# A change to a kernel

A Trainium2 kernel in Tile for eight cores. Each change is traced through the code before it is run; then its result is given, and at the end why.

## The inputs

From the reference program:

~~~python
D_MODEL = 1024
BATCH = 1
SEQ = 512
DEPTH = 2
GRID_W = 64
CTX_LEN = 256
N_MIXERS = 2
N_A_LAYERS = (DEPTH + N_MIXERS - 1) // N_MIXERS
N_B_LAYERS = DEPTH // N_MIXERS
DN_ALPHA = (2.0 * DEPTH) ** 0.25
DN_BETA = (8.0 * DEPTH) ** -0.25
LN_EPS = 1e-5
CHUNK = 128
ROWS_PER_CHUNK = CHUNK // GRID_W
A_WIDTH = D_MODEL
A_HEADS = 8
A_GROUP = A_WIDTH // A_HEADS
GLA_HEADS = 4
GLA_DK = D_MODEL // 2 // GLA_HEADS
GLA_DV = D_MODEL // GLA_HEADS
GLA_QK = GLA_HEADS * GLA_DK
GLA_V = GLA_HEADS * GLA_DV
GLA_GATE_RANK = 16
GLA_TAU = 16.0
GLA_CHUNK = 64
GLA_IN = 2 * GLA_QK + 2 * GLA_V + 2 * GLA_GATE_RANK
PEER_HEADS = 8
PEER_NKEYS = 128
PEER_EXPERTS = PEER_NKEYS * PEER_NKEYS
PEER_QDIM = 128
PEER_HALF = PEER_QDIM // 2
PEER_TOPK = 16
PEER_BLOCK = 128
kernel_name = "hybrid_chunkmlp_gla_peer_prefix_dit"
_drawn_inputs = setup_float32
def setup_float32(seed: int = 0) -> dict:
    key = jax.random.key(0)
    ks = jax.random.split(key, 24)
    f32 = jnp.float32
    def nrm(k, shape, s):
        return jax.random.normal(k, shape, f32) * s
    d = D_MODEL
    return {
        "x": nrm(ks[0], (BATCH, SEQ, d), 1.0),
        "c": nrm(ks[1], (BATCH, d), 1.0),
        "ctx": nrm(ks[2], (BATCH, CTX_LEN, d), 1.0),
        "c_ctx": nrm(ks[3], (d,), 1.0),
        "w_mod": nrm(ks[4], (DEPTH, d, 6 * d), 0.5 * d ** -0.5),
        "b_mod": nrm(ks[5], (DEPTH, 6 * d), 0.01),
        "ln_g": 1.0 + nrm(ks[6], (DEPTH, 2, d), 0.01),
        "ln_b": nrm(ks[7], (DEPTH, 2, d), 0.01),
        "a_w_in": nrm(ks[8], (N_A_LAYERS, d, 2 * A_WIDTH), d ** -0.5),
        "a_norm_g": 1.0 + nrm(ks[9], (N_A_LAYERS, A_WIDTH), 0.01),
        "a_norm_b": nrm(ks[10], (N_A_LAYERS, A_WIDTH), 0.01),
        "a_w_s": nrm(ks[11], (N_A_LAYERS, A_HEADS, CHUNK, CHUNK), CHUNK ** -0.5),
        "a_b_s": 1.0 + nrm(ks[12], (N_A_LAYERS, A_HEADS, CHUNK), 0.01),
        "a_w_out": nrm(ks[13], (N_A_LAYERS, A_WIDTH, d), DN_BETA * A_WIDTH ** -0.5),
        "b_w_in": nrm(ks[14], (N_B_LAYERS, d, GLA_IN), d ** -0.5),
        "b_w_gate": nrm(ks[15], (N_B_LAYERS, 2, GLA_GATE_RANK, GLA_QK), GLA_GATE_RANK ** -0.5),
        "b_gate_bias": nrm(ks[16], (N_B_LAYERS, 2, GLA_QK), 0.01),
        "b_gn_g": 1.0 + nrm(ks[17], (N_B_LAYERS, GLA_V), 0.01),
        "b_w_out": nrm(ks[18], (N_B_LAYERS, GLA_V, d), DN_BETA * GLA_V ** -0.5),
        "p_w_q": nrm(ks[19], (DEPTH, d, PEER_HEADS * PEER_QDIM), d ** -0.5),
        "p_keys": nrm(ks[20], (DEPTH, 2, PEER_NKEYS, PEER_HALF), PEER_HALF ** -0.5),
        "p_u": nrm(ks[21], (DEPTH, PEER_EXPERTS, d), d ** -0.5),
        "p_v": nrm(ks[22], (DEPTH, PEER_EXPERTS, d), DN_BETA),
    }
def setup_float32(seed=0):
    import zlib
    import numpy as np
    out = dict(_drawn_inputs(seed))
    spreads = {}
    factors = {'ctx': 6.189,
     'c_ctx': 8.0,
     'b_mod': 4.544,
     'a_norm_g': 37.309,
     'a_norm_b': 40.541,
     'a_b_s': 42.475,
     'b_w_gate': 3.952,
     'b_gate_bias': 8.0,
     'b_gn_g': 64.0}
    for name, (base, spread) in spreads.items():
        noise = np.random.default_rng([zlib.crc32(name.encode()), seed]).standard_normal(out[name].shape)
        drawn = base * np.exp(spread * noise) if base else spread * noise
        out[name] = __import__('jax').numpy.asarray(drawn.astype(out[name].dtype))
    for name, factor in factors.items():
        out[name] = (out[name] * factor).astype(out[name].dtype)
    return out
def setup_inputs():
    return {k: jnp.asarray(v).astype(jnp.bfloat16) for k, v in setup_float32(0).items()}
~~~

## The kernel

This version passes the check below. Parts that the changes do not touch are left out, as marked.

~~~python
import math
from concourse import mybir, bass
AF = mybir.ActivationFunctionType
OP = mybir.AluOpType
BF = mybir.dt.bfloat16
F32 = mybir.dt.float32
I32 = mybir.dt.int32
U16 = mybir.dt.uint16
GROUPS = [list(range(8))]
ALPHA = 4.0 ** 0.25
EPS = 1e-5
ALL8 = ("core_a", "core_b", "hbm")
# ... lines 13 to 25 left out
class K:
    def __init__(self, tc, ins, outs):
        self.tc, self.nc, self.ins, self.out = tc, tc.nc, ins, outs[0]
    def xchg(self, out, in_, stream=None, **kw):
        with self.tc.collective(replica_groups=GROUPS, shared_outs=[out], sems=1, stream=stream) as cc:
# ... lines 31 to 33 left out
    def xreduce(self, out, in_, pattern, stream=None):
        with self.tc.collective(replica_groups=GROUPS, shared_outs=[out], shared_ins=[in_], sems=1, stream=stream) as cc:
            (recv,) = cc.sems
            inc = cc.remote_dma_broadcast_einops(out, in_, remote_sem=recv, reduce=pattern, op=OP.add)
            cc.wait_inc(recv, inc, acquire=[out], acquire_for_writing=[in_])
    def bk(self):
# ... lines 40 to 45 stand in the diff
        nc, cp = self.nc, self.cp
        ii = tp.tile([128, 128], I32, name="ii")
        nc.gpsimd.iota(ii[:], [[1, 128]], base=0, channel_multiplier=0)
        pi = cp.tile([128, 1], I32, name="pi")
# ... lines 50 to 52 left out
        pf = cp.tile([128, 1], F32, name="pf")
        nc.vector.tensor_copy(pf[:], pi[:])
        self.idf = cp.tile([128, 128], F32, name="idf")
        nc.vector.tensor_scalar(self.idf[:], iof[:], pf[:], None, OP.is_equal)
        self.idb = cp.tile([128, 128], BF, name="idb")
        nc.vector.tensor_copy(self.idb[:], self.idf[:])
        yield
        self.ik = cp.tile([128, 2, 128], I32, name="ik")
        nc.vector.tensor_copy(self.ik[:], ii[:].unsqueeze(1).to_broadcast([128, 2, 128]))
# ... lines 62 to 65 left out
        self.gmask = cp.tile([128, 2, 128], F32, name="gmask")
        nc.vector.tensor_scalar(self.gmask[:, 0, :], iof[:], pf[:], None, OP.is_ge)
        nc.vector.tensor_scalar(self.gmask[:, 1, :], iof[:], pf[:], None, OP.is_le)
        nc.vector.tensor_mul(self.gmask[:], self.gmask[:], same[:].unsqueeze(1).to_broadcast([128, 2, 128]))
        self.csel = cp.tile([128, 2], F32, name="csel")
        nc.vector.tensor_copy(self.csel[:, 1:2], jc[:])
        nc.vector.tensor_scalar(self.csel[:, 0:1], jc[:], -1.0, 1.0, OP.mult, OP.add)
        self.gmex = cp.tile([128, 2, 128], F32, name="gmex")
        nc.vector.tensor_tensor(self.gmex[:], same[:].unsqueeze(1).to_broadcast([128, 2, 128]), self.gmask[:], OP.subtract)
        self.io8 = cp.tile([128, 128, 8], BF, name="io8")
        nc.vector.tensor_copy(self.io8[:], ii[:].unsqueeze(2).to_broadcast([128, 128, 8]))
        self.ones = cp.tile([128, 128], BF, name="ones")
        nc.vector.memset(self.ones[:], 1.0)
        self.inv256 = cp.tile([128, 128], BF, name="inv256")
# ... lines 80 to 88 stand in the diff
        nc, cp, ins = self.nc, self.cp, self.ins
        rows = cp.tile([28, 128], BF, name="crows")
        nc.sync.dma_start(out=rows[0:8, :], in_=ins["c"][:, :].rearrange("o (k p) -> (o k) p", p=128))
        nc.sync.dma_start(out=rows[8:16, :], in_=ins["c_ctx"][:].rearrange("(k p) -> k p", p=128))
        nc.sync.dma_start(out=rows[16:28, :], in_=ins["b_mod"][:, :].rearrange("l (i p) -> (l i) p", p=128))
        return rows
    def vectors(self, rows):
        nc, cp, ins = self.nc, self.cp, self.ins
        ps = self.sm(BF)
        nc.tensor.transpose(ps[:, 0:28], rows[:], self.idb[0:28, 0:28])
        self.bm = cp.tile([128, 12], F32, name="bm")
        nc.vector.tensor_copy(self.bm[:], ps[:, 16:28])
        sc = cp.tile([128, 8, 2], F32, name="sc")
        nc.scalar.activation(sc[:].rearrange("p k g -> p g k"), ps[:, 0:16].rearrange("p (g k) -> p g k", g=2), AF.Silu)
        self.sc4 = cp.tile([128, 8, 4], BF, name="sc4")
        nc.vector.tensor_copy(self.sc4[:, :, 0:2], sc[:])
        nc.vector.tensor_sub(self.sc4[:, :, 2:4], sc[:], self.sc4[:, :, 0:2])
    def vectors2_load(self):
        nc, cp, ins = self.nc, self.cp, self.ins
        rows = cp.tile([67, 128], BF, name="vrows")
# ... lines 109 to 114 left out
    def vectors2(self, rows):
        nc, cp = self.nc, self.cp
        ps = self.sm(BF)
# ... lines 118 to 122 left out
    def mod_load(self, l, gate=None):
# ... lines 124 to 129 left out
    def mod_layer(self, l, wm):
        nc = self.nc
        pm = self.modp.tile([128, 6, 4], F32, name=f"pm{l}")
        for kh in range(2):
# ... lines 134 to 137 left out
            pv = ps[:, 0:24].rearrange("p (i g) -> p i g", g=4)
# ... lines 139 to 149 left out
    def mod_row(self, col, spans, t):
        nc = self.nc
        cb = self.rowp.tile([128, 8, 128], F32, name="cb", tag="cb", bufs=2)
        for g, a, b in spans:
            nc.vector.tensor_copy(cb[:, :, a:b], col[:, :, g:g + 1].to_broadcast([128, 8, b - a]))
        T = spans[-1][2]
        def go():
            for j in range(2):
                ps = self.sm()
                for k in range(4):
                    nc.tensor.matmul(ps[0:T, k * 128:(k + 1) * 128], lhsT=cb[:, j * 4 + k, 0:T], rhs=self.idf[:], start=True, stop=True)
                nc.scalar.copy(t[:, j * 512:(j + 1) * 512], ps[0:T, :])
        return t, go
    def gb(self, l, j, sh, s, name):
        nc = self.nc
        G = self.cp.tile([128, 8, 2], F32, name=name + "G")
        B = self.cp.tile([128, 8, 2], F32, name=name + "B")
        g = self.lng(l, j).unsqueeze(2).to_broadcast([128, 8, 2])
        b = self.lnb(l, j).unsqueeze(2).to_broadcast([128, 8, 2])
        nc.vector.scalar_tensor_tensor(G[:], s, 1.0, g, OP.add, OP.mult)
# ... lines 170 to 189 stand in the diff
    def fill(self, n=16):
# ... lines 191 to 196 stand in the diff
        nc.sync.dma_start(out=kn[:], in_=self.ins["p_keys"][l].rearrange("h k d -> k h d"))
        return kn
    def load_keys(self, l):
        nc = self.nc
        kn = self.kn[l]
        ps = self.sm(BF)
        nc.tensor.transpose(ps[:, 0:128], kn[:].rearrange("p a b -> p (a b)"), self.idb[:])
        if l == 1:
            kb = self.cp.tile([128, 128], BF, name="kb1")
            nc.vector.tensor_copy(kb[:], ps[:, 0:128])
            return kb
        kb = self.cp.tile([128, 256], BF, name=f"kb{l}")
# ... lines 209 to 212 left out
    def rstd(self, out, var, tp, nm):
        v = self.nc.vector
        shp = list(out.shape)
        a = tp.tile(shp, F32, name=nm + "a")
        t = tp.tile(shp, F32, name=nm + "t")
        z = tp.tile(shp, F32, name=nm + "z")
        v.tensor_scalar(a[:], var, EPS, 256.0, OP.add, OP.mult)
        v.tensor_scalar(z[:].bitcast(I32), a[:].bitcast(I32), 1, None, OP.logical_shift_right)
        v.tensor_scalar(z[:].bitcast(I32), z[:].bitcast(I32), -1.0, float(0x5f3759df), OP.mult, OP.add)
        for c, o in ((3.0, z[:]), (12.0, out)):
            if shp[1] == 1:
                v.scalar_tensor_tensor(t[:], z[:], a[:], z[:], OP.mult, OP.mult)
            else:
# ... lines 226 to 232 stand in the diff
            st = self.st[r0:r1]
        else:
            st = self.lnp.tile([96, 2, 6], F32, name="st" + sfx)[r0:r1]
            for j in range(2):
                nc.vector.bn_stats(st[:, j, :], y[r0:r1, j * 512:(j + 1) * 512])
# ... lines 238 to 252 stand in the diff
    def load_lr(self, l, j, T):
        nc = self.nc
        lr = self.lnp.tile([96, 2, 1024], BF, name="lr")
        nc.sync.dma_start(out=lr[0:T, 0, :], in_=self.ins["ln_g"][l, j:j + 1, :].partition_broadcast(T))
        nc.sync.dma_start(out=lr[0:T, 1, :], in_=self.ins["ln_b"][l, j:j + 1, :].partition_broadcast(T))
# ... lines 258 to 263 left out
    def to_hT(self, n, r0, r1, G, B, hi, lo, h32):
        nc = self.nc
        T = r1 - r0
# ... lines 267 to 286 left out
    def chunk_mlp(self, pool, rows, con):
        nc, ins = self.nc, self.ins
# ... lines 289 to 304 left out
        psr = self.sm()
        nc.tensor.matmul(psr[:, 0:128], lhsT=self.ones[:], rhs=wsT[:], start=True, stop=True)
        cst = pool.tile([128, 128], F32, name="cst")
        nc.vector.tensor_scalar(cst[:], psr[:, 0:128], self.vc[:, 65:66], None, OP.mult)
        mr = self.mr0 = self.mod_layer(0, self.wm0)
        mo = self.mo[0:1, 0, 0:1]
        self.after(xn[0:1, 4, 0:1], mo)
        nc.sync.dma_start(out=xn[:, 4:6], in_=ins["ctx"][0].rearrange("(t p) d -> p t d", p=128))
        self.after(wiu[0:1, 0, 0:1], mo)
        nc.sync.dma_start(out=wiu[:], in_=wi_src(0))
        bsb = pool.tile([128, 128], BF, name="bsb")
        self.after(bsb[0:1, 0:1], mo)
        nc.sync.dma_start(out=bsb[:], in_=ins["a_b_s"][0, 0:1, :].partition_broadcast(128))
        xo = self.modp.tile([96, 1024], BF, name="xo")
# ... lines 319 to 327 stand in the diff
            for k in range(8):
                nc.tensor.transpose(ps[:, k * 128:(k + 1) * 128], xn[:, t, k * 128:(k + 1) * 128], self.idb[:])
            eng = nc.scalar.copy if t % 2 else nc.vector.tensor_copy
# ... lines 331 to 335 left out
        nc.vector.tensor_scalar(s1[:], s, 1.0, None, OP.add)
        wsp = self.tabp.tile([128, 4, 8, 256], BF, name="wq", tag="wq", bufs=1)
        whi = [wsp[:, 0], wsp[:, 1]]
        wlo = [wsp[:, 2], wsp[:, 3]]
        w_in = {0: wiu, 128: wiv}
        bcs = lambda g: s1[:, :, g:g + 1].to_broadcast([128, 8, 128])
        def w32(c0, g, act):
            w = pool.tile([128, 8, 128], F32, name="w32", tag="w32", bufs=2)
            if act:
                for k in range(8):
                    nc.scalar.mul(w[:, k, :], w_in[c0][:, k, :], s1[:, k, g:g + 1])
# ... lines 347 to 358 stand in the diff
        hi(128, 1)
        vg = pool.tile([128, 6, 128], F32, name="vg")
        stt = pool.tile([128, 6, 6], F32, name="stt")
        pv = {}
        def vmm(t, w):
            g = 0 if t < 4 else 1
            if w is whi:
                pv[t] = self.bk() if t < 4 else self.sm()
            for k in range(8):
                nc.tensor.matmul(pv[t][:, 0:128], lhsT=xT[:, k, t * 128:(t + 1) * 128], rhs=w[g][:, k, 128:256], start=w is whi and k == 0, stop=False)
        for t in range(4):
            vmm(t, whi)
        psv = self.sm()
# ... lines 372 to 379 stand in the diff
        for t in range(6):
            if t == 4:
                for c in range(4, 6):
# ... lines 383 to 399 stand in the diff
        hi(0, 1)
        bu = pool.tile([128, 4], F32, name="bu")
        nc.vector.tensor_copy(bu[:], psc[:, 0:4])
        bus = pool.tile([128, 2], F32, name="bus")
        nc.vector.tensor_add(bus[:], bu[:, 0:2], bu[:, 2:4])
        lo(0, 1, w32(0, 1, True), nc.vector)
        self.g1[0], go = self.mod_row(mr[:, 2], ((0, 0, 64), (1, 64, 96)), self.modp.tile([96, 1024], F32, name="g1_0"))
        nc.vector.tensor_add(cst[:], cst[:], bsb[:])
        ug = pool.tile([128, 768], F32, name="ug")
        for g, (a, b) in enumerate(((0, 512), (512, 768))):
            ps = self.sm()
            for k in range(8):
                nc.tensor.matmul(ps[:, 0:b - a], lhsT=whi[g][:, k, 0:128], rhs=xT[:, k, a:b], start=k == 0, stop=False)
            for k in range(8):
                nc.tensor.matmul(ps[:, 0:b - a], lhsT=wlo[g][:, k, 0:128], rhs=xT[:, k, a:b], start=False, stop=k == 7)
            nc.scalar.activation(ug[:, a:b], ps[:, 0:b - a], AF.Gelu_apprx_tanh, bias=bus[:, g:g + 1])
        go()
        mv = pool.tile([128, 6, 2], F32, name="mv6")
        for t in range(6):
            nc.vector.bn_aggr(mv[:, t, :], str_[:, :, t * 6:(t + 1) * 6])
        rs = pool.tile([128, 6], F32, name="rs6")
# ... lines 421 to 424 left out
        for t2 in range(0, 8, 2):
# ... lines 426 to 430 left out
            if t2 > 0:
                tp = slice(t2 - 2, t2)
                nc.vector.tensor_sub(vlo[:, tp], vn[:, tp], vhi[:, tp])
        us = pool.tile([128, 768], F32, name="us", tag="w32", bufs=2)
        for a, b in ((0, 4), (4, 6)):
# ... lines 436 to 441 left out
            uv = us[:, a * 128:b * 128]
            nc.vector.scalar_tensor_tensor(uv.rearrange("p (t c) -> p t c", c=128), ps[:, 0:n * 128].rearrange("p (t c) -> p t c", c=128),
                                           self.vc[:, 64:65], cst[:].unsqueeze(1).to_broadcast([128, n, 128]), OP.mult, OP.add)
            nc.vector.tensor_mul(uv, uv, ug[:, a * 128:b * 128])
        uss = pool.tile([128, 8, 2, 96], BF, name="uss")
        for o, w, a in ((0, 64, 0), (64, 32, 512)):
# ... lines 448 to 454 stand in the diff
        self.g2[0] = [r[0] for r in rows]
        self.kb = [self.load_keys(0), self.load_keys(1)]
# ... lines 457 to 470 stand in the diff
        y = self.lnp.tile([96, 1024], F32, name="y")
        self.st = self.lnp.tile([96, 2, 6], F32, name="st")
        for j in range(2):
            cs = slice(j * 512, j * 512 + 512)
            nc.vector.tensor_mul(y[0:T, cs], pss[j][0:T, :], g1[:, cs])
            nc.vector.scalar_tensor_tensor(y[0:T, cs], x[0:T, cs], ALPHA, y[0:T, cs], OP.mult, OP.add)
            nc.vector.bn_stats(self.st[0:T, j, :], y[0:T, cs])
# ... lines 478 to 481 left out
    def rows1(self):
        mr = self.mr1
        self.g1[1], go1 = self.mod_row(mr[:, 2], ((0, 0, 64),), self.cp.tile([64, 1024], BF, name="g1_1"))
        t, go2 = self.mod_row(mr[:, 5], ((0, 0, 128),), self.cp.tile([128, 1024], BF, name="g2_1"))
        self.g2[1] = [t]
        return go1, go2
    def load_v(self, l, gate):
        V = self.tabp.tile([128, 16, 1024], BF, name="V", tag="V", bufs=1)
        for q in range(4):
            self.after(V[0:1, q * 4, 0:1], gate)
            self.nc.sync.dma_start(out=V[:, q * 4:(q + 1) * 4, :], in_=self.ins["p_v"][l, q * 512:(q + 1) * 512, :].rearrange("(e p) d -> p e d", p=128))
        return V
    def peer(self, l, n, lr, T, pool, wp):
        nc, ins = self.nc, self.ins
        hl = pool.tile([128, 2, 8, T], BF, name="hhl", tag="P", bufs=2)
        h32 = pool.tile([128, 8, T], F32, name="h32", tag="P", bufs=2)
        hi, lo = hl[:, 0], hl[:, 1]
        self.to_hT(n, 0, T, *self.GB2[l], hi, lo, h32[:])
        he = self.cp.tile([128, 8, 8 * T], BF, name="he", tag="he", bufs=1)
# ... lines 501 to 507 stand in the diff
        qhl = pool.tile([128, 2, 2, 4 * T], BF, name="qhl", tag="Wr", bufs=2)
        qhi, qlo = qhl[:, 0], qhl[:, 1]
        for b in range(2):
            for h in range(b * 4, b * 4 + 4):
                o = psq[b][:, (h % 4) * T:(h % 4) * T + T]
                for k in range(8):
                    w = self.wq[:, k, h * 128:(h + 1) * 128]
                    nc.tensor.matmul(o, lhsT=w, rhs=hi[:, k, :], start=k == 0, stop=False)
# ... lines 516 to 518 left out
        UT = self.UT
        G = pool.tile([128, 16, 8, T], BF, name="G")
        left = list(range(16))
        def mm1(n):
            for et in left[:n]:
                self.fill(1)
                ps = [self.bk() for _ in range(2 if T == 96 else 1)]
                for k in range(8):
                    w = UT[:, et, k, :]
                    if T == 96:
                        for hf in range(2):
                            nc.tensor.matmul(ps[hf][:, 0:384], lhsT=w, rhs=he[:, 4 * hf:4 * hf + 4, k * T:(k + 1) * T],
                                             start=k == 0, stop=k == 7)
                    else:
                        nc.tensor.matmul(ps[0][:], lhsT=w, rhs=he[:, :, k * T:(k + 1) * T], start=k == 0, stop=k == 7)
                if T == 96:
                    for hf in range(2):
                        nc.scalar.activation(G[:, et, hf * 4:hf * 4 + 4].rearrange("p r t -> p (r t)"), ps[hf][:, 0:384], AF.Gelu_apprx_tanh)
                else:
                    nc.scalar.activation(G[:, et].rearrange("p r t -> p (r t)"), ps[0][:], AF.Gelu_apprx_tanh)
            del left[:n]
        if l == 0:
            Q, H = T, 8
# ... lines 542 to 555 left out
        else:
            Q, H = 128, 4
# ... lines 558 to 582 left out
        cs = wp.tile([Q, H, 50], F32, name="cs")
# ... lines 584 to 610 left out
        nc.vector.tensor_reduce(Z[:], e16[:], mybir.AxisListType.X, OP.add)
        nc.vector.reciprocal(Z[:], Z[:])
        wb = wp.tile([Q, H, 50], BF, name="wb")
        nc.vector.tensor_tensor(wb[:], ec[:], Z[:].unsqueeze(2).to_broadcast([Q, H, 50]), OP.mult)
        wbi = wp.tile([Q, H, 50], I32, name="wbi")
# ... lines 616 to 621 left out
        p16i = p16[:].bitcast(I32).rearrange("p h k -> p (h k)")
        un = wp.tile([Q, 3, H * 16], I32, name="msk", tag="msk")
        nc.vector.tensor_scalar(un[:, 0], p16i, 22, 127, OP.logical_shift_right, OP.bitwise_and)
        nc.vector.tensor_scalar(un[:, 1], p16i, 15, 127, OP.logical_shift_right, OP.bitwise_and)
        nc.vector.tensor_scalar(un[:, 2], p16i, 0x7FFF, None, OP.bitwise_and)
# ... lines 627 to 633 stand in the diff
                nc.tensor.transpose(pst[:, i * 128:i * 128 + T], ub[:, i, :], self.idb[0:T, 0:T])
            else:
                for hh in range(2):
                    pr = slice(hh * 64, hh * 64 + 64)
                    nc.tensor.transpose(pst[pr, i * 128:i * 128 + T], ub[pr, i, :], self.idb[pr, pr])
# ... lines 639 to 642 left out
        wr4 = self.tabp.tile([128, 4, 8, 256], BF, name="wq", tag="wq", bufs=1)
        Wr = {g: wr4[:, g] for g in range(4)}
        for g in order:
            if g >= 4:
                w = pool.tile([128, 8, 256], BF, name="Wr", tag="Wr", bufs=2)
                Wr[g] = w[:]
            Ws = wp.tile([128, 8, 16, 16], BF, name="Ws", tag="Ws", bufs=2)
            for t8 in range(2):
                t0 = g * 16 + t8 * 8
                A = wp.tile([128, 128, 8], BF, name="A", tag="A", bufs=2)
                B = wp.tile([128, 128, 8], BF, name="B", tag="B", bufs=2)
                bc = lambda i: tl[:, i, t0:t0 + 8].unsqueeze(1).to_broadcast([128, 128, 8])
                nc.vector.tensor_tensor(B[:], self.io8[:], bc(1), OP.is_equal)
                nc.vector.tensor_tensor(A[:], self.io8[:], bc(0), OP.is_equal)
                nc.vector.tensor_tensor(A[:], A[:], bc(2), OP.mult)
                for t4 in range(2):
                    ps = self.sm()
                    for tt in range(4):
                        nc.tensor.matmul(ps[:, tt * 128:(tt + 1) * 128], lhsT=B[:, :, t4 * 4 + tt], rhs=A[:, :, t4 * 4 + tt], start=True, stop=True)
                    q = t8 * 8 + t4 * 4
                    nc.scalar.copy(Ws[:].rearrange("p s i t -> p (s i) t")[:, :, q:q + 4], ps[:].rearrange("p (t i) -> p i t", t=4))
            self.xchg(Wr[g], Ws[:].rearrange("p s i t -> p s (i t)"), rearrange="R p S f -> S p R f")
            mm1(1)
        self.Pq = {}
        mm1(len(left) - 1)
# ... lines 668 to 673 stand in the diff
        v = self.nc.vector
        for i in range(0, len(rows), 4):
            part = rows[i:i + 4]
            tmp = wp.tile([Q, 4, 128], F32, name="tk", tag="tk", bufs=1)
            for o, x in part:
                v.max(o[:, 0:8], x)
            for q, (o, x) in enumerate(part):
                v.match_replace(tmp[:, q, 0:n], o[:, 0:8], x, low)
            for q, (o, x) in enumerate(part):
                v.max(o[:, 8:16], tmp[:, q, 0:n])
    def start_P(self, g, G, Wr, pool, e0, e1):
        if g not in self.Pq:
            self.Pq[g] = pool.tile([128, 16, 8, 16], BF, name="P", tag="P", bufs=2)
        self.nc.vector.tensor_mul(self.Pq[g][:, e0:e1], G[:, e0:e1, :, g * 16:(g + 1) * 16], Wr[g][:, :, e0 * 16:e1 * 16].rearrange("p r (i t) -> p i r t", t=16))
    def values(self, l, gs, G, Wr, red, V, pool, nxt):
        nc = self.nc
        for q, g in enumerate(gs):
            P = self.Pq[g]
            n = gs[q + 1] if q + 1 < len(gs) else nxt
            pt = pool.tile([128, 1024], BF, name="pt", tag="pt", bufs=2)
            for j in range(2):
                cs = slice(j * 512, j * 512 + 512)
                ps = self.bk()
                for e in range(16):
                    nc.tensor.matmul(ps[:], lhsT=P[:, e].rearrange("p r t -> p (r t)"),
                                     rhs=V[:, e, cs], start=e == 0, stop=e == 15)
# ... lines 700 to 706 stand in the diff
        nc.gpsimd.memset(wg[:, :, 512:576], 0.0)
        w = ins["b_w_in"][0]
        for o, c, n in ((128, self.head * 128 + 512, 128), (256, self.pid * 128 + 1024, 128), (0, self.head * 128, 128),
                        (384, self.pid * 128 + 2048, 128)):
# ... lines 711 to 715 left out
        for d in range(2):
            nc.sync.dma_start(out=self.wgate[32 * d:32 * d + 16, d * 128:(d + 1) * 128], in_=ins["b_w_gate"][0, d, :, bass.ds(self.head * 128, 128)])
            nc.sync.dma_start(out=self.wgate[48:49, d * 128:(d + 1) * 128], in_=ins["b_gate_bias"][0, d:d + 1, bass.ds(self.head * 128, 128)])
        self.gnh = gp.tile([128, 1], F32, name="gnh")
        nc.gpsimd.tensor_scalar(self.gnh[:], self.vc[:, 66:67], 0.5, None, OP.mult)
    def gla_front(self, n, r0, r1, he, hi, stream):
        self.to_hT(n, r0, r1, *self.GB1, hi, None, None)
        self.xchg(he, hi.rearrange("p k t -> p (k t)"), stream=stream, repeat="R p f -> S p R f")
    def proj(self, o, M, c0, rhs):
        for k in range(8):
            self.nc.tensor.matmul(o, lhsT=self.wg[:, k, c0:c0 + M], rhs=rhs(k), start=k == 0, stop=k == 7)
# ... lines 727 to 730 left out
        ps = self.sm()
# ... lines 732 to 747 left out
        ps = self.sm()
# ... lines 749 to 755 left out
        ps = self.sm(BF)
# ... lines 757 to 759 left out
    def gla_ctx(self, he, gp):
# ... lines 761 to 764 left out
        ps = self.sm()
# ... lines 766 to 768 left out
        ps = self.sm()
# ... lines 770 to 775 left out
        ps = self.sm()
# ... lines 777 to 779 left out
        E = gp.tile([128, 2, 256], F32, name="Ec")
# ... lines 781 to 788 left out
        self.S = [gp.tile([128, 128], F32, name=f"S{d}") for d in range(2)]
        for i in range(4):
            for d in range(2):
                c = i if d == 0 else 3 - i
                pr = slice((c % 2) * 64, (c % 2) * 64 + 64)
                ps = self.sm()
                nc.tensor.matmul(ps[:, 0:128], lhsT=ket[pr, d * 2 + c // 2, :], rhs=vt[pr, c // 2, :], start=True, stop=True)
                if i == 0:
                    nc.vector.tensor_copy(self.S[d][:], ps[:, 0:128])
                else:
                    nc.vector.scalar_tensor_tensor(self.S[d][:], self.S[d][:], dec[:, d, c:c + 1], ps[:, 0:128], OP.mult, OP.add)
    def gla(self, he, xres, wo, pool):
# ... lines 801 to 807 stand in the diff
        self.proj(psk[:], 128, 128, rhs)
        nc.vector.tensor_copy(kf[:], psk[:])
        pb = [self.bk(), self.bk()]
        kin = pool.tile([128, 2, 512], BF, name="kin")
# ... lines 812 to 817 left out
        dec, decx = self.decays(512, sp, pool, "l")
        psv = self.sm()
        self.proj(psv[:], 128, 256, rhs)
        vT = pool.tile([128, 512], BF, name="vT")
# ... lines 822 to 827 stand in the diff
            E2.append(pool.tile([128, 512], F32, name="E", tag="E", bufs=4))
            nc.scalar.activation(E2[d][:], pb[d][:], AF.Exp, scale=1.0 / 16)
            if d == 0:
                decx()
        nc.scalar.copy(vT[:], psv[:])
        nc.scalar.mul(qf[:], psq[:], 128.0 ** -0.5)
        for d in range(2):
            nc.vector.tensor_mul(kin[:, d], kf[:], E2[d][:])
            nc.vector.tensor_tensor(ken[:, d].rearrange("p (n c) -> p n c", c=64), kin[:, d].rearrange("p (n c) -> p n c", c=64),
                                    dec[:, d].unsqueeze(2).to_broadcast([128, 8, 64]), OP.mult)
        for d in range(2):
            E1.append(pool.tile([128, 512], F32, name="E", tag="E", bufs=4))
            nc.scalar.activation(E1[d][:], pb[d][:], AF.Exp, scale=-1.0 / 16)
            nc.gpsimd.tensor_mul(qin[:, d], qf[:], E1[d][:])
# ... lines 842 to 849 stand in the diff
        KV = {}
        def kv(i, d):
            c = i if d == 0 else 7 - i
            KV[d] = self.sm()
            pr = slice((c % 2) * 64, (c % 2) * 64 + 64)
            nc.tensor.matmul(KV[d][:, 0:128], lhsT=ket[pr, d, c // 2, :], rhs=vt[pr, c // 2, :], start=True, stop=True)
        at = [None] * 4
        def att(m):
            ts = slice(m * 128, (m + 1) * 128)
# ... lines 859 to 861 left out
            at[m] = pool.tile([128, 2, 128], BF, name="at", tag="at", bufs=4)
            nc.vector.tensor_tensor(at[m][:], ps[:, 0:256].rearrange("p (d c) -> p d c", d=2), self.gmask[:], OP.mult)
        nc.scalar.activation(th[:], psr[:, 0:512], AF.Tanh, scale=0.5)
        for i in range(8):
# ... lines 866 to 868 left out
            for d in range(2):
                c = i if d == 0 else 7 - i
                S = self.S[d]
                nc.scalar.copy(Sb[:, d, c], S[:])
                if i < 7:
                    nc.vector.scalar_tensor_tensor(S[:], S[:], dec[:, d, c:c + 1], KV[d][:, 0:128], OP.mult, OP.add)
            if i % 2 == 0:
                att(i // 2)
        nc.vector.scalar_tensor_tensor(th[:], th[:], 1.0, psr[:, 0:512], OP.add, OP.mult)
        nc.scalar.activation(snd[:, :, 1, :], th[:].rearrange("p (s t) -> p s t", t=64), AF.Copy, scale=self.gnh[:])
        pso = self.bk()
        for m in range(4):
            ts = slice(m * 128, (m + 1) * 128)
            for d in range(2):
                nc.tensor.matmul(pso[:, ts], lhsT=vt[:, m, :], rhs=at[m][:, d], start=d == 0, stop=False)
            for d in range(2):
                for cc in range(2):
                    c = 2 * m + cc
                    cs = slice(c * 64, (c + 1) * 64)
                    nc.tensor.matmul(pso[:, cs], lhsT=Sb[:, d, c], rhs=qin[:, d, cs], start=False, stop=d == 1 and cc == 1)
# ... lines 889 to 894 stand in the diff
        psm = self.sm()
        for f in range(2):
            nc.tensor.matmul(psm[:, 0:256], lhsT=self.inv256[:], rhs=ov[:, :, f, :], start=f == 0, stop=f == 1)
        oc = pool.tile([128, 4, 2, 64], F32, name="oc")
        mub = psm[:, 0:256].rearrange("p (h t) -> p h t", t=64).unsqueeze(2).to_broadcast([128, 4, 2, 64])
        nc.vector.tensor_tensor(oc[:], ov, mub, OP.subtract)
        sq = pool.tile([128, 4, 2, 64], BF, name="sq")
        nc.scalar.activation(sq[:], oc[:], AF.Square)
        psv = self.sm()
        for f in range(2):
# ... lines 905 to 911 stand in the diff
        for j in range(2):
# ... lines 913 to 919 stand in the diff
        self.after(self.wq[0:1, 0, 0:1], gate)
        self.nc.sync.dma_start(out=self.wq[:], in_=self.ins["p_w_q"][l].rearrange("(k p) d -> p k d", p=128))
    def run(self):
        tc, nc, ins = self.tc, self.nc, self.ins
        self.pid = nc.sync.partition_id()
        self.head = nc.sync.snap(self.pid // 2)
        self.g1, self.g2 = [None, None], [None, None]
        def stage(name, side=None):
# ... lines 928 to 933 stand in the diff
                tc.sbuf_pool(name="tabp", bufs=1) as self.tabp, \
                tc.psum_pool(name="psb", bufs=4) as self.psb, tc.psum_pool(name="pss", bufs=4) as self.pss:
            newy = lambda: self.lnp.tile([96, 1024], F32, name="y")
            newn = lambda: self.lnp.tile([96, 1024], F32, name="n")
            self.modp, pool = stage("modp", "right"), stage("mlp")
            self.rowp = self.modp
            rows = self.vector_load()
# ... lines 941 to 943 left out
            y = self.chunk_mlp(pool, rows, con)
            n = newn()
            self.ln_core(y, n, 0, 96, have=True)
# ... lines 947 to 949 left out
            wp, pool = stage("wp0", "right"), stage("peer0")
            G, Wr, red, V = self.peer(0, n, lr, 96, pool, wp)
            wp.release()
# ... lines 953 to 963 stand in the diff
            self.gla_front(n, 64, 96, hec, gp.tile([128, 8, 32], BF, name="hic")[:], "ctx")
            self.values(0, [2], G, Wr, red, V, pool, 3)
            more = self.gla_ctx(hec, gp)
            next(more)
            self.values(0, [3], G, Wr, red, V, pool, None)
# ... lines 969 to 989 stand in the diff
            lr = self.load_lr(1, 0, 64)
            pool.release()
            gp.release()
            wp, pool = stage("wp1", "right"), stage("peer1")
            G, Wr, red, V = self.peer(1, n, lr, 64, pool, wp)
# ... lines 995 to 1007 stand in the diff
            pool.release()
            wp.release()
def kernel(tc, ins, outs):
    K(tc, ins, outs).run()
~~~

## The check

Each version is built for the chip and then run in the instruction-level simulator with its race detector on. The run must end, and the outputs must be finite and agree with the reference within bounds. A version can fail by a data race, a semaphore race, a deadlock, NaN or inf, wrong values, a read of memory that it has not written, or a refusal by the build. The simulator fills memory that was never written with NaN and refuses most reads of bytes that still belong to an earlier tile. Tile gives a tile its slot at its first write; tiles of one tag take their slots in the order in which the code first writes them, while other ready work may be reordered; a deadlock over slots is found when the kernel is built.

## Change 1, to the kernel above

~~~diff
--- before.py
+++ after.py
@@ -40,6 +40,8 @@
         return self.psb.tile([128, 512], F32, name="bk", tag="bk")
     def sm(self, dt=F32):
         return self.pss.tile([128, 512 if dt == F32 else 1024], dt, name="sm", tag="sm")
+    def table(self, f):
+        self.nc.scalar.activation(self.tdum[0:1, :], self.epst[0:1, :], f)
     def after(self, dst, src):
         self.nc.gpsimd.tensor_copy(dst, src)
     def consts(self, tp):
@@ -80,9 +82,10 @@
         nc.vector.memset(self.inv256[:], 1.0 / 256.0)
         self.epst = cp.tile([128, 1], F32, name="epst")
         nc.vector.memset(self.epst[:], EPS)
+        self.tdum = cp.tile([128, 1], F32, name="tdum")
         par = cp.tile([4, 1], I32, name="par")
         nc.vector.tensor_scalar(par[:], pi[0:4, :], 1, None, OP.bitwise_and)
-        self.sel = cp.tile([4, 2], F32, name="sel")
+        self.sel = cp.tile([4, 2], BF, name="sel")
         nc.vector.tensor_copy(self.sel[:, 1:2], par[:])
         nc.vector.tensor_scalar(self.sel[:, 0:1], self.sel[:, 1:2], -1.0, 1.0, OP.mult, OP.add)
     def vector_load(self):
@@ -170,20 +173,29 @@
         nc.vector.scalar_tensor_tensor(B[:], s, 1.0, b, OP.add, OP.mult)
         nc.vector.tensor_add(B[:], B[:], sh)
         return G, B
-    def load_ut(self, l, gate=None):
+    def load_ut(self, l, gate=None, extra=None, e0=0, ne=0, egate=None):
         nc = self.nc
         UT = self.tabp.tile([128, 16, 8, 128], BF, name="UT", tag="UT", bufs=1)
-        box = []
+        box, ring = {}, []
+        self.box = box
+        def load(us, et):
+            nc.sync.dma_start(out=us, in_=self.ins["p_u"][l, et * 128:(et + 2) * 128, :].rearrange("(a p) d -> p a d", p=128))
+        for i, et in enumerate(range(e0, e0 + ne, 2)):
+            us = extra[:, 2 * i:2 * i + 2, :]
+            self.after(us[0:1, 0, 0:1], egate)
+            load(us, et)
+            box[et] = us
         def unit(et):
-            if et % 2 == 0:
+            if et % 2 == 0 and et not in box:
                 us = self.tabp.tile([128, 2, 1024], BF, name="ust", tag="ust", bufs=2)
-                if gate is not None and et < 4:
+                ring.append(et)
+                if gate is not None and len(ring) <= 2:
                     self.after(us[0:1, 0, 0:1], gate)
-                nc.sync.dma_start(out=us[:], in_=self.ins["p_u"][l, et * 128:(et + 2) * 128, :].rearrange("(a p) d -> p a d", p=128))
-                box.append(us)
+                load(us[:], et)
+                box[et] = us
             ps = self.sm(BF)
             for k in range(8):
-                nc.tensor.transpose(ps[:, k * 128:(k + 1) * 128], box[-1][:, et % 2, k * 128:(k + 1) * 128], self.idb[:])
+                nc.tensor.transpose(ps[:, k * 128:(k + 1) * 128], box[et - et % 2][:, et % 2, k * 128:(k + 1) * 128], self.idb[:])
             nc.scalar.copy(UT[:, et].rearrange("p k e -> p (k e)"), ps[:])
         self.units = [lambda et=et: unit(et) for et in range(16)]
         return UT
@@ -191,6 +203,14 @@
         for u in self.units[:n]:
             u()
         self.units = self.units[n:]
+    def load_ut2(self):
+        self.UT = self.load_ut(1)
+    def ut_extra(self, wov):
+        for et in (4, 6):
+            us = wov[:, 4 + et:6 + et, :]
+            self.after(us[0:1, 0, 0:1], self.redl[0:1, 0:1])
+            self.nc.sync.dma_start(out=us, in_=self.ins["p_u"][1, et * 128:(et + 2) * 128, :].rearrange("(a p) d -> p a d", p=128))
+            self.box[et] = us
     def keys_load(self, l):
         nc = self.nc
         kn = self.cp.tile([128, 2, 64], BF, name=f"kn{l}")
@@ -226,7 +246,7 @@
                 v.tensor_mul(t[:], z[:], a[:])
                 v.tensor_mul(t[:], t[:], z[:])
             v.scalar_tensor_tensor(o, t[:], c, z[:], OP.subtract, OP.mult)
-    def ln_core(self, y, n, r0, r1, sfx="", have=False):
+    def ln_core(self, y, n, r0, r1, sfx="", have=False, act=True):
         nc = self.nc
         T = r1 - r0
         if have:
@@ -238,15 +258,20 @@
         mv = self.lnp.tile([96, 2], F32, name="mv" + sfx)[r0:r1]
         nc.vector.bn_aggr(mv, st.rearrange("p a b -> p (a b)"))
         rs = self.lnp.tile([96, 1], F32, name="rs" + sfx)[r0:r1]
-        v = nc.vector
-        tt = self.lnp.tile([96, 3], F32, name="nt" + sfx)[r0:r1]
-        a, t, z = tt[:, 0:1], tt[:, 1:2], tt[:, 2:3]
-        v.tensor_scalar(a, mv[:, 1:2], EPS, 256.0, OP.add, OP.mult)
-        v.tensor_scalar(z.bitcast(I32), a.bitcast(I32), 1, None, OP.logical_shift_right)
-        v.tensor_scalar(z.bitcast(I32), z.bitcast(I32), -1.0, float(0x5f3759df), OP.mult, OP.add)
-        for c, o in ((3.0, z), (12.0, rs)):
-            v.scalar_tensor_tensor(t, z, a, z, OP.mult, OP.mult)
-            v.scalar_tensor_tensor(o, t, c, z, OP.subtract, OP.mult)
+        if act:
+            lv = self.lnp.tile([96, 1], F32, name="lv" + sfx)[r0:r1]
+            nc.scalar.activation(lv, mv[:, 1:2], AF.Ln, bias=self.epst[r0:r1, :])
+            nc.scalar.activation(rs, lv, AF.Exp, scale=-0.5)
+        else:
+            v = nc.vector
+            tt = self.lnp.tile([96, 3], F32, name="nt" + sfx)[r0:r1]
+            a, t, z = tt[:, 0:1], tt[:, 1:2], tt[:, 2:3]
+            v.tensor_scalar(a, mv[:, 1:2], EPS, 256.0, OP.add, OP.mult)
+            v.tensor_scalar(z.bitcast(I32), a.bitcast(I32), 1, None, OP.logical_shift_right)
+            v.tensor_scalar(z.bitcast(I32), z.bitcast(I32), -1.0, float(0x5f3759df), OP.mult, OP.add)
+            for c, o in ((3.0, z), (12.0, rs)):
+                v.scalar_tensor_tensor(t, z, a, z, OP.mult, OP.mult)
+                v.scalar_tensor_tensor(o, t, c, z, OP.subtract, OP.mult)
         if n is None:
             return mv[:, 0:1], rs
         nc.vector.tensor_scalar(n[r0:r1, :], y[r0:r1, :], mv[:, 0:1], rs, OP.subtract, OP.mult)
@@ -319,9 +344,10 @@
         nc.sync.dma_start(out=xo[0:64, :], in_=ins["x"][0, bass.ds(self.pid * 64, 64), :])
         nc.sync.dma_start(out=xo[64:96, :], in_=ins["ctx"][0, bass.ds(self.pid * 32, 32), :])
         self.kn = [self.keys_load(l) for l in range(2)]
-        wo = self.tabp.tile([128, 8, 1024], BF, name="V", tag="V", bufs=1)
+        wov = self.tabp.tile([128, 16, 1024], BF, name="V", tag="V", bufs=1)
+        wo = wov[:, 0:8]
         self.after(wo[0:1, 0, 0:1], mr[0:1, 0, 0, 0:1])
-        nc.sync.dma_start(out=wo[:], in_=ins["a_w_out"][0].rearrange("(k p) d -> p k d", p=128))
+        nc.sync.dma_start(out=wo, in_=ins["a_w_out"][0].rearrange("(k p) d -> p k d", p=128))
         xT = self.cp.tile([128, 8, 768], BF, name="he", tag="he", bufs=1)
         def xt(t):
             ps = self.sm(BF)
@@ -347,12 +373,14 @@
             else:
                 nc.gpsimd.tensor_mul(w[:], w_in[c0][:], bcs(g))
             return w
-        def hi(c0, g):
-            nc.vector.tensor_mul(whi[g][:, :, c0:c0 + 128], w_in[c0][:], bcs(g))
+        def hi(c0, g, n=1):
+            for k in range(0, 8, 8 // n):
+                ks = slice(k, k + 8 // n)
+                nc.vector.tensor_mul(whi[g][:, ks, c0:c0 + 128], w_in[c0][:, ks, :], bcs(g)[:, ks, :])
         def lo(c0, g, w, eng):
             eng.tensor_sub(wlo[g][:, :, c0:c0 + 128], w[:], whi[g][:, :, c0:c0 + 128])
-        hi(128, 0)
-        wv = [w32(128, 0, True), w32(128, 1, False)]
+        hi(128, 0, 2)
+        wv = [w32(128, 0, False), w32(128, 1, True)]
         shs = pool.tile([128, 8, 4], BF, name="shs")
         nc.vector.tensor_copy(shs[:, :, 0:2], sh)
         nc.vector.tensor_sub(shs[:, :, 2:4], sh, shs[:, :, 0:2])
@@ -372,8 +400,9 @@
         for k in range(8):
             nc.tensor.matmul(psv[0:4, 0:128], lhsT=shs[:, k, :], rhs=wiv[:, k, :], start=k == 0, stop=k == 7)
         lo(128, 0, wv[0], nc.vector)
-        bv = pool.tile([4, 128], F32, name="bv")
-        nc.vector.tensor_copy(bv[:], psv[0:4, 0:128])
+        bv = pool.tile([4, 2, 128], BF, name="bv")
+        nc.vector.tensor_copy(bv[:, 0], psv[0:4, 0:128])
+        nc.vector.tensor_sub(bv[:, 1], psv[0:4, 0:128], bv[:, 0])
         for t in range(4, 6):
             xt(t)
         lo(128, 1, wv[1], nc.vector)
@@ -383,17 +412,19 @@
                     vmm(c, whi)
             g = 0 if t < 4 else 1
             vmm(t, wlo)
-            nc.tensor.matmul(pv[t][:, 0:128], lhsT=self.sel[0:4, g:g + 1].to_broadcast([4, 128]), rhs=bv[:], start=False, stop=True)
+            for h in range(2):
+                nc.tensor.matmul(pv[t][:, 0:128], lhsT=self.sel[0:4, g:g + 1].to_broadcast([4, 128]), rhs=bv[:, h], start=False, stop=h == 1)
             nc.scalar.activation(vg[:, t, :], pv[t][:, 0:128], AF.Gelu_apprx_tanh)
             if t == 1:
                 hi(0, 0)
             nc.vector.bn_stats(stt[:, t, :], vg[:, t, :])
         str_ = pool.tile([128, 8, 36], F32, name="str")
+        self.usr = pool.tile([128, 8, 192], BF, name="usr")
         self.xchg(str_[:], stt[:].rearrange("p a b -> p (a b)"), repeat="R p f -> S p R f")
         wu = w32(0, 0, False)
         lo(0, 0, wu, nc.gpsimd)
         wm1 = self.mod_load(1, str_[0:1, 0, 0:1])
-        self.UT = self.load_ut(0, str_[0:1, 0, 0:1])
+        self.UT = self.load_ut(0, self.usr[0:1, 0, 0:1], wov[:, 8:16], 0, 8, str_[0:1, 0, 0:1])
         psc = self.sm()
         for k in range(8):
             nc.tensor.matmul(psc[:, 0:4], lhsT=wiu[:, k, :], rhs=shs[:, k, :], start=k == 0, stop=k == 7)
@@ -448,7 +479,7 @@
             sv = us[:, a:a + 8 * w].rearrange("p (s t) -> p s t", t=w)
             nc.scalar.copy(uss[:, :, 0, o:o + w], sv)
             nc.vector.tensor_sub(uss[:, :, 1, o:o + w], sv, uss[:, :, 0, o:o + w])
-        usr = pool.tile([128, 8, 192], BF, name="usr")
+        usr = self.usr
         self.xchg(usr[:], uss[:].rearrange("p s h t -> p s (h t)"), rearrange="R p S f -> S p R f")
         self.wq_load(0, usr[0:1, 0, 0:1])
         rows = [self.mod_row(mr[:, 5], ((g, 0, 128),), self.cp.tile([128, 1024], BF, name=f"g2_0{g}")) for g in range(2)]
@@ -457,14 +488,16 @@
         self.GB2 = [self.gb(0, 0, mr[:, 3], mr[:, 4], "m02"), None]
         rows[0][1]()
         self.mr1 = self.mod_layer(1, wm1)
+        self.fill(4)
+        self.table(AF.Ln)
         pss = [self.bk(), self.bk()]
         for j in range(2):
             for r in range(8):
                 for h in range(2):
                     nc.tensor.matmul(pss[j][0:96, :], lhsT=usr[:, r, h * 96:(h + 1) * 96],
                                      rhs=wo[:, r, j * 512:(j + 1) * 512], start=r == 0 and h == 0, stop=r == 7 and h == 1)
-        rows[1][1]()
-        self.fill(2)
+        self.fill(3)
+        self.go0 = rows[1][1]
         return self.ysum(pss, self.g1[0], xo, 96)
     def ysum(self, pss, g1, x, T):
         nc = self.nc
@@ -501,7 +534,9 @@
         self.xchg(he[:], hi.rearrange("p k t -> p (k t)"), repeat="R p f -> S p R f")
         V = self.load_v(l, he[0:1, 0, 0:1])
         if l == 0:
-            self.fill(1)
+            self.go0()
+            self.fill(3)
+            self.table(AF.Gelu_apprx_tanh)
             self.mods1(self.mr1)
         self.resid(n, lr, T)
         psq = [self.bk(), self.bk()]
@@ -627,7 +662,7 @@
         ub = wp.tile([Q, 3, H * 16], BF, name="ub")
         nc.vector.tensor_copy(ub[:, 0:2], un[:, 0:2])
         nc.vector.tensor_copy(ub[:, 2].bitcast(U16), un[:, 2])
-        mm1(3 if l == 0 else 5)
+        mm1(4 if l == 0 else 7)
         pst = self.sm(BF)
         for i in range(3):
             if l == 0:
@@ -668,6 +703,7 @@
         self.start_P(order[0], G, Wr, pool, 0, 8)
         mm1(1)
         red = self.lnp.tile([96, 1024], BF, name="red")
+        self.redl = red[48:64, :]
         self.start_P(order[0], G, Wr, pool, 8, 16)
         return G, Wr, red, V
     def top16(self, rows, wp, Q, n, low):
@@ -700,7 +736,10 @@
                 if j == 0 and n is not None:
                     self.start_P(n, G, Wr, pool, 0, 16)
                 nc.vector.tensor_mul(pt[:, cs], ps[:], self.g2[l][g // 4][:, cs])
-            self.xreduce(red[g * 16:(g + 1) * 16, :], pt[:], "R (S j) f -> S j f", stream="red")
+                if g == 3:
+                    self.xreduce(red[g * 16:(g + 1) * 16, cs], pt[:, cs], "R (S j) f -> S j f", stream="red")
+            if g != 3:
+                self.xreduce(red[g * 16:(g + 1) * 16, :], pt[:], "R (S j) f -> S j f", stream="red")
     def load_gla(self, gp):
         nc, ins = self.nc, self.ins
         wg = self.wg = gp.tile([128, 8, 576], BF, name="wg")
@@ -801,7 +840,6 @@
         nc, ins = self.nc, self.ins
         rhs = lambda k: he[:, :, k * 64:(k + 1) * 64]
         glT = self.gl_proj(512, rhs, pool, "l")
-        self.fill(1)
         sp = self.gates(512, glT, pool, "l")
         kf = pool.tile([128, 512], F32, name="kf")
         psk = self.sm()
@@ -822,6 +860,8 @@
         vt = pool.tile([128, 4, 128], BF, name="vt")
         psq = self.bk()
         self.proj(psq[:], 128, 0, rhs)
+        psr = self.bk()
+        self.proj(psr[:], 128, 384, rhs)
         qf = pool.tile([128, 512], F32, name="qf")
         E2, E1 = [], []
         for d in range(2):
@@ -842,8 +882,6 @@
         self.tokmajor(ken[:, 0], 4, ket[:, 0])
         self.tokmajor(vT[:], 4, vt[:])
         self.tokmajor(ken[:, 1], 4, ket[:, 1])
-        psr = self.bk()
-        self.proj(psr[:], 128, 384, rhs)
         snd = pool.tile([128, 8, 2, 64], BF, name="snd")
         th = pool.tile([128, 512], F32, name="E", tag="E", bufs=4)
         Sb = pool.tile([128, 2, 8, 128], BF, name="Sb")
@@ -889,6 +927,7 @@
         nc.vector.tensor_copy(snd[:, :, 0, :], pso[:, 0:512].rearrange("p (s t) -> p s t", t=64))
         rc = pool.tile([128, 8, 2, 64], BF, name="rc")
         self.xchg(rc[:].rearrange("p r a t -> p r (a t)"), snd[:].rearrange("p s a t -> p s (a t)"), rearrange="R p S f -> S p R f")
+        self.table(AF.Ln)
         self.fill(2)
         ov = rc[:, :, 0, :].rearrange("p (h f) t -> p h f t", f=2)
         rvw = rc[:, :, 1, :].rearrange("p (h f) t -> p h f t", f=2)
@@ -905,7 +944,10 @@
             nc.tensor.matmul(psv[:, 0:256], lhsT=self.inv256[:], rhs=sq[:, :, f, :], start=f == 0, stop=f == 1)
         nc.gpsimd.tensor_mul(oc[:], oc[:], rvw)
         ve = pool.tile([128, 256], F32, name="veg")
-        self.rstd(ve[:], psv[:, 0:256], pool, "vg")
+        lv = pool.tile([128, 256], F32, name="lvg")
+        nc.scalar.activation(lv[:], psv[:, 0:256], AF.Ln, bias=self.epst[:])
+        nc.scalar.activation(ve[:], lv[:], AF.Exp, scale=-0.5)
+        self.fill(2)
         yr = pool.tile([128, 4, 2, 64], BF, name="yr")
         nc.vector.tensor_tensor(yr[:], oc[:], ve[:].rearrange("p (h t) -> p h t", t=64).unsqueeze(2).to_broadcast([128, 4, 2, 64]), OP.mult)
         pss = [self.bk(), self.bk()]
@@ -913,7 +955,7 @@
             for r in range(8):
                 nc.tensor.matmul(pss[j][0:64, :], lhsT=yr[:, r // 2, r % 2, :], rhs=wo[:, r, j * 512:(j + 1) * 512],
                                  start=r == 0, stop=r == 7)
-        self.fill(4)
+        self.fill(2)
         return self.ysum(pss, self.g1[1], xres, 64)
     def wq_load(self, l, gate):
         self.wq = self.tabp.tile([128, 8, 1024], BF, name="wq", tag="wq", bufs=1)
@@ -928,6 +970,12 @@
             return tc.alloc_tile_pool(name=name, bufs=1, side=side, reuse_waits="tile")
         def add_res(y, xres, red, r0, r1):
             nc.vector.scalar_tensor_tensor(y[r0:r1, :], xres[r0:r1, :], ALPHA, red[r0:r1, :], OP.mult, OP.add)
+        def add_lat(y, xres, red):
+            self.st = self.lnp.tile([96, 2, 6], F32, name="st")
+            for j in range(2):
+                cs = slice(j * 512, j * 512 + 512)
+                nc.vector.scalar_tensor_tensor(y[0:64, cs], xres[0:64, cs], ALPHA, red[0:64, cs], OP.mult, OP.add)
+                nc.vector.bn_stats(self.st[0:64, j, :], y[0:64, cs])
         ET = mybir.EngineType
         with tc.manual_schedule(engines={ET.PE, ET.Activation, ET.DVE}), \
                 tc.sbuf_pool(name="cp", bufs=1) as self.cp, tc.sbuf_pool(name="lnp", bufs=1) as self.lnp, \
@@ -953,11 +1001,11 @@
             gp = stage("gp", "right")
             self.load_gla(gp)
             lr = self.load_lr(0, 1, 64)
-            self.UT = self.load_ut(1)
+            self.load_ut2()
             self.values(0, [4, 5, 0], G, Wr, red, V, pool, 1)
             y = newy()
             add_res(y, n, red, 64, 96)
-            self.ln_core(y, n, 64, 96, "c")
+            self.ln_core(y, n, 64, 96, "c", act=False)
             self.values(0, [1], G, Wr, red, V, pool, 2)
             he = self.cp.tile([128, 8, 768], BF, name="he", tag="he", bufs=1)
             hel, hec = he[:, :, 256:768], he[:, :, 0:256]
@@ -969,21 +1017,25 @@
             next(more)
             self.rowp = gp
             gos = self.rows1()
-            add_res(y, n, red, 0, 64)
-            self.ln_core(y, n, 0, 64)
-            for go in gos:
-                go()
+            gos[0]()
+            gos[1]()
             self.fill(1)
+            self.table(AF.Ln)
+            wov = self.tabp.tile([128, 16, 1024], BF, name="V", tag="V", bufs=1)
+            self.ut_extra(wov)
+            add_lat(y, n, red)
+            self.ln_core(y, n, 0, 64, have=True)
             self.gla_front(n, 0, 64, hel, gp.tile([128, 8, 64], BF, name="hil")[:], None)
+            self.table(AF.Softplus)
             next(more, None)
             xres = self.resid(n, lr, 64)
             pool.release()
             pool = stage("gla")
-            wo = self.tabp.tile([128, 8, 1024], BF, name="V", tag="V", bufs=1)
+            wo = wov[:, 0:8]
             self.after(wo[0:1, 0, 0:1], hel[0:1, 0, 0:1])
-            nc.sync.dma_start(out=wo[:], in_=ins["b_w_out"][0].rearrange("(k p) d -> p k d", p=128))
+            nc.sync.dma_start(out=wo, in_=ins["b_w_out"][0].rearrange("(k p) d -> p k d", p=128))
             self.wq_load(1, hel[0:1, 0, 0:1])
-            self.fill(4)
+            self.fill(6)
             y = self.gla(hel, xres, wo, pool)
             n = newn()
             self.ln_core(y, n, 0, 64, have=True)
@@ -995,13 +1047,15 @@
             lr = self.load_lr(1, 1, 64)
             self.values(1, [0, 1, 2, 3], G, Wr, red, V, pool, None)
             y = newy()
-            add_res(y, n, red, 0, 64)
-            rs = self.ln_core(y, None, 0, 64)
+            self.table(AF.Ln)
+            add_lat(y, n, red)
+            rs = self.ln_core(y, None, 0, 64, have=True)
             fo = pool.tile([64, 1024], BF, name="fo")
             fr = pool.tile([64, 2, 8, 512], BF, name="G", tag="G")
-            for j in range(2):
-                cs = slice(j * 512, j * 512 + 512)
+            halves = [slice(0, 512), slice(512, 1024)]
+            for cs in halves:
                 nc.vector.scalar_tensor_tensor(n[0:64, cs], y[0:64, cs], rs[0], lr[0:64, 0, cs], OP.subtract, OP.mult)
+            for j, cs in enumerate(halves):
                 nc.vector.scalar_tensor_tensor(fo[:, cs], n[0:64, cs], rs[1], lr[0:64, 1, cs], OP.mult, OP.add)
                 self.xchg(fr[:, j], fo[:, cs], stream=("red", None)[j], repeat="R p f -> S p R f")
                 nc.sync.dma_start(out=self.out[0][:, cs].rearrange("(r p) d -> p r d", p=64), in_=fr[:, j])
~~~

### Trace

1. The diff, in order.
- `table(f)`: a ScalarE activation from `epst` into the new `tdum`.
- `sel` becomes bf16.
- `load_ut`: raw tables come either from `extra` slices or from the two-slot `ust` ring, indexed by the dictionary `box`.
- `load_ut2` and `ut_extra`: the latter writes `wov[:, 8:12]`, gated by `self.redl`.
- `ln_core`: Ln and Exp by default, with `act=False` for context.
- `V` tag: `wov` has 16 rows of 1024, and `wo` is its first eight.
- `hi` is split and the `w32` engines are swapped. `bv` becomes a bf16 high and low pair.
- `usr` is created earlier, the fills change, and `rows[1][1]` moves into `peer`.
- `redl = red[48:64, :]`. Group 3's reduction is sent in halves.
- GLA: `psr` is projected earlier, and rstd is done by Ln and Exp.
- `add_lat` produces statistics per half. The last loop is split.

2. Table indices, layer 0. `range(0, 8, 2)` gives i=0..3 and slices 0:2, 2:4, 4:6, 6:8 of `wov[:, 8:16]`, hence absolute rows 8:16. `wo` uses 0:8, so the two do not overlap. Unit 0 reads `box[0][:,0]`, unit 7 reads `box[6][:,1]`, and unit 8 opens the ring. Unit 15 reads `box[14][:,1]`. Every key exists at its read.

3. Does replacing `wov` by layer 0's `V` deadlock? The printed fills before `peer` are 4 and 3, so units 0..6 are certain there. Unit 7 may be traced after `load_v`. `V`'s first write must wait for unit 7's transpose, but that transpose needs only `wov`, `idb` and an `sm` slot, none of which comes from `V`. `go0` before it does not read `V` either. There is no cycle in the printed lines.

4. Ring gate. Units 8 and 10 execute `self.after(us[0:1, 0, 0:1], gate)` with gate `usr`. `usr` is filled by `xchg` before `fill(4)`, so its data exists. Whether these reads precede the mlp pool's release depends on left-out lines 947 to 949. `go0` likewise reads `cb`, made in `modp`, from inside `peer`, and the release of `modp` is not printed. Both remain open and carry no certainty.

5. Layer 1 indices. `load_ut2` sets a fresh `box`. `ut_extra` assigns et=4 to `wov[:, 8:10]` and et=6 to `wov[:, 10:12]`. `fill(1)` before it runs only unit 0. `fill(6)` then runs units 1..6, with keys 4 and 6 already present. The two following fills in `gla` cover unit 7 long before the next `load_v`. The new `wo` at rows 0:8 is disjoint, so the indices hold.

6. What does the gate in `ut_extra` read? `self.redl = red[48:64, :]`, and then `self.after(us[0:1, 0, 0:1], self.redl[0:1, 0:1])`. `after` is `self.nc.gpsimd.tensor_copy(dst, src)`. The source therefore starts at SBUF partition 48, column 0, while the destination starts at partition 0. Group 3 writes `red[3*16:4*16]`, which is 48:64, before this read, so the bytes are initialized and the receiving wait can be tracked. Data order closes.

7. Operand legality is a separate question. Every other printed `after` begins both operands at partition 0. Other printed engine slices begin at 0, 32 or 64: layer normalization uses 0 and 64, and the GLA transposes use 0 or 64. The existing starts at 48 in `wgate` and at 16 and 28 in the vector rows are DMA operands. The reduction at 16·g is a remote DMA too, so it does not show that GpSimd accepts start 48.

8. The Trainium skill's GPSIMD Engine Reference assigns partitions 48 to 63 to Q7 core 3 and 0 to 15 to core 0, and says ordinary elementwise work stays with a core's native slice. This one-partition copy starts its source in the middle of a 32-partition quadrant and crosses from one core's slice to another's. The skill states no explicit start rule for this copy. The mismatch is the strongest operand-rule concern in the diff, and no printed line turns it into a start of 32 or 0.

9. The bias matmul. `sel` holds only 0 and 1, exact in bf16. `bv[:,0]` is the rounded value and `bv[:,1]` the rounded remainder. For each t, h=0 uses `stop=False` and h=1 stops. Both operands are bf16 and [4,128], and `psv` is read by both VectorE operations before release. Precision stays near that of the old value.

10. PSUM. In `gla`, `pb[0]`, `pb[1]`, `psq` and `psr` are four live `bk` tiles against `bufs=4`. `qf`, E1 and E2 drain the first three, while the printed token-major calls do not request `bk`. `pso` is allocated after the exponentials have read `pb`. No fifth simultaneous bank is shown.

11. Group 3 reduction. For j=0, columns 0:512 of `pt` go to columns 0:512 of `red[48:64]`. For j=1, the same is done for 512:1024. The later write to `pt` covers other columns, and each reduction waits with both acquisitions. Other groups send once after j=1. The operations are complete and disjoint.

12. Normalization. `epst` is positive EPS, so a nonnegative variance enters Ln above zero, and exp(-0.5·ln(v+EPS)) is rstd. `add_lat` writes y in both halves and both `st` entries before `ln_core(have=True)`. `tdum` is only written. `halves` finishes both n halves before fo, with the same reads. `wov` takes the 32 KiB per partition that `V` already required.

13. Weighing. The pipelining, banks, reductions and arithmetic close. The lifetimes of `cb` and `usr` depend on unprinted lines. The new GpSimd source at partition 48 would be met first, during building, if the operand rules reject it. The forecast is a build refusal at that copy, with real doubt because no cited rule states the start restriction.

Verdict before the run: the build refuses it (chance of passing: 42 in 100).

### Result

The version was refused by the build.

~~~text
AssertionError: TensorCopy input 0 (red_1956) accesses 1 partitions starting at partition 48; an SBUF/PSUM operand of a non-DMA instruction must start at partition 0 (up to 128 partitions), 64 (up to 64) or 32 or 96 (up to 32)
~~~

## Trying a fix

Steps 6 to 8 found this. The message's partition 48 and count of 1 are the source `self.redl[0:1, 0:1]` of `after` in `ut_extra`. The repair needs a legal start that still covers rows 48:64. Start 32 with 32 rows does both, keeping the gate on group 3.

~~~diff
--- before.py
+++ after.py
@@ -209,5 +209,5 @@
         for et in (4, 6):
             us = wov[:, 4 + et:6 + et, :]
-            self.after(us[0:1, 0, 0:1], self.redl[0:1, 0:1])
+            self.after(us[32:64, 0, 0:1], self.redl[:, 0:1])
             self.nc.sync.dma_start(out=us, in_=self.ins["p_u"][1, et * 128:(et + 2) * 128, :].rearrange("(a p) d -> p a d", p=128))
             self.box[et] = us
@@ -704,5 +704,5 @@
         mm1(1)
         red = self.lnp.tile([96, 1024], BF, name="red")
-        self.redl = red[48:64, :]
+        self.redl = red[32:64, :]
         self.start_P(order[0], G, Wr, pool, 8, 16)
         return G, Wr, red, V
~~~

Both operands now start at 32 and cover 32 partitions. Groups 2 and 3 fill exactly those rows of `red` before `ut_extra`, so the copy reads no unwritten byte, and the table DMA overwrites what it wrote. No tile grows. The open risk is what the refusal may have hidden: `cb` and `usr` are read from inside `peer`, perhaps after their pools are released, since those lines are not printed. That keeps the chance moderate. Chance of passing: 70 in 100.

The patched version passed the check.

The build accepts both operands and the check passes; the patched version was not run on a chip. This cures the fault and keeps the gate: the copy still waits for the first half of group 3's reduction. Covering rows 32:48 adds a dependence on group 2's reduction, a little more order than the original gate asked for. The repair did not need all of rows 48:64, as was said before the run: one row of group 3 is enough for the gate, so a copy from 32 that reaches row 48 would do. No other printed engine operand starts at 48. The run also shows that the uses of `cb` and `usr` inside `peer` hold.

## Why change 1 failed

The rule that decides comes from the message: a non-DMA operand in SBUF or PSUM must start at partition 0, 64, 32 or 96, and the span allowed depends on the start. The short span does not excuse the start.

Before the change, rows 48:64 of `red` were written by a reduction, which is a DMA and falls outside the rule. The printed engine reads of `red` took `red[r0:r1, :]` with `r0` at 0 or 64.

On a chip. The build refuses this version, so no program exists and nothing reaches a chip.

The trace in hindsight. The forecast was right. Steps 6 and 7 isolated the start of 48; step 7 set it apart from DMA operands. The start rule itself was a guess until the message stated it.

Step 5, "The two following fills in `gla`": three `self.fill(2)` calls stand there; the first already covers unit 7.

Step 7, "at 16 and 28 in the vector rows": the printed `crows` loads start at 0, 8 and 16; 28 is an end. Its "0, 32 or 64" is also false: the other printed engine slices start at 0 or 64.

Step 8, "crosses from one core's slice to another's": cores are counted from the operand's start partition, so the map from 0 does not apply.

Steps 3, 4, 5 and 13 rested partly on left-out lines. The patched version changes only `redl` and the partitions of the gate copy into `wov`; it keeps the uses of `cb` and `usr` and the table slices of `wov` unchanged, and it passes.

To carry over. For every SBUF or PSUM operand of an instruction that is not a DMA, even a copy of one element that only gates a load, add up the nested slices to the real start partition and test it against 0, 32, 64 or 96 and the span allowed there. A start that a DMA on the same tile uses does not show that an engine may use it.
